# A change to a kernel

A Trainium2 kernel in raw Bass. Each change is traced through the code before it is run; then its result is given, and at the end why.

## The inputs

From the reference program:

~~~python
D_MODEL = 1024
BATCH = 1
SEQ = 1024
DEPTH = 1
DEC_BATCH = 1
DEC_SEQ = 32
PAST_LEN = 512
CHUNK = 64
D_PLE = 256
D_MIX = D_MODEL
D_A = D_MIX // 4
H_A = 4
GMLP_CHUNK = 128
D_B = D_MIX // 4
CONV_W = 3
D_C = D_MIX // 2
H_C = 4
DV_C = D_C // H_C
DK_C = DV_C // 2
GATE_RANK = 16
GATE_TAU = 16.0
D_FF = 2816
EPS = 1e-6
SPLIT_SIZES = (D_A, D_A, D_B, D_B, D_B, H_C * DK_C, H_C * DK_C, D_C, D_C, GATE_RANK)
P_TOT = sum(SPLIT_SIZES)
SPLIT_IDX = tuple(int(s) for s in np.cumsum(SPLIT_SIZES)[:-1])
kernel_name = "hybrid_streaming_gmlp_conv_gla_step"
_drawn_inputs = setup_inputs
def setup_inputs(seed: int = 0) -> dict:
    key = jax.random.key(seed)
    ks = jax.random.split(key, 32)
    def nrm(k, shape, scale=1.0):
        return jax.random.normal(k, shape, jnp.float32) * scale
    def gain(k, shape):
        return 1.0 + 0.05 * jax.random.normal(k, shape, jnp.float32)
    return {
        "x_prompt": nrm(ks[0], (BATCH, SEQ, D_MODEL)),
        "x_sample": nrm(ks[1], (DEC_BATCH, DEC_SEQ, D_MODEL)),
        "p_prompt": nrm(ks[2], (DEPTH, BATCH, SEQ, D_PLE)),
        "p_sample": nrm(ks[3], (DEPTH, DEC_BATCH, DEC_SEQ, D_PLE)),
        "state_conv": nrm(ks[4], (DEPTH, DEC_BATCH, CONV_W - 1, D_B)),
        "state_gla": nrm(ks[5], (DEPTH, DEC_BATCH, H_C, DK_C, DV_C), 0.5),
        "norm_ffn1": gain(ks[6], (DEPTH, D_MODEL)),
        "w_ffn1_gate": nrm(ks[7], (DEPTH, D_MODEL, D_FF), D_MODEL ** -0.5),
        "w_ffn1_up": nrm(ks[8], (DEPTH, D_MODEL, D_FF), D_MODEL ** -0.5),
        "w_ffn1_down": nrm(ks[9], (DEPTH, D_FF, D_MODEL), D_FF ** -0.5),
        "norm_mix": gain(ks[10], (DEPTH, D_MODEL)),
        "w_in": nrm(ks[11], (DEPTH, D_MODEL, P_TOT), D_MODEL ** -0.5),
        "w_s": nrm(ks[12], (DEPTH, H_A, GMLP_CHUNK, GMLP_CHUNK), GMLP_CHUNK ** -0.5),
        "b_s": 1.0 + 0.01 * jax.random.normal(ks[13], (DEPTH, H_A, GMLP_CHUNK), jnp.float32),
        "conv_w": nrm(ks[14], (DEPTH, CONV_W, D_B), CONV_W ** -0.5),
        "w_gate2": nrm(ks[15], (DEPTH, GATE_RANK, H_C * DK_C), GATE_RANK ** -0.5),
        "b_gate2": nrm(ks[16], (DEPTH, H_C * DK_C), 0.1),
        "gla_norm": gain(ks[17], (DEPTH, D_C)),
        "w_o": nrm(ks[18], (DEPTH, D_MIX, D_MODEL), D_MIX ** -0.5),
        "norm_ffn2": gain(ks[19], (DEPTH, D_MODEL)),
        "w_ffn2_gate": nrm(ks[20], (DEPTH, D_MODEL, D_FF), D_MODEL ** -0.5),
        "w_ffn2_up": nrm(ks[21], (DEPTH, D_MODEL, D_FF), D_MODEL ** -0.5),
        "w_ffn2_down": nrm(ks[22], (DEPTH, D_FF, D_MODEL), D_FF ** -0.5),
        "norm_ple": gain(ks[23], (DEPTH, D_MODEL)),
        "w_ple_gate": nrm(ks[24], (DEPTH, D_MODEL, D_MODEL), D_MODEL ** -0.5),
        "w_ple_proj": nrm(ks[25], (DEPTH, D_PLE, D_MODEL), D_PLE ** -0.5),
        "final_norm": gain(ks[26], (D_MODEL,)),
    }
def setup_inputs(seed=0):
    import zlib
    import numpy as np
    out = dict(_drawn_inputs(seed))
    spreads = {}
    factors = {'b_s': 8.0, 'gla_norm': 3.966, 'norm_ffn2': 3.879, 'norm_ple': 8.0}
    for name, (base, spread) in spreads.items():
        noise = np.random.default_rng([zlib.crc32(name.encode()), seed]).standard_normal(out[name].shape)
        drawn = base * np.exp(spread * noise) if base else spread * noise
        out[name] = __import__('jax').numpy.asarray(drawn.astype(out[name].dtype))
    for name, factor in factors.items():
        out[name] = (out[name] * factor).astype(out[name].dtype)
    return out
~~~

## The kernel

This version passes the check below. Parts that the changes do not touch are left out, as marked.

~~~python
from contextlib import ExitStack
import concourse.bass as bass
from concourse import mybir
P = 128
F32 = mybir.dt.float32
F32R = mybir.dt.float32r
ALU = mybir.AluOpType
ACT = mybir.ActivationFunctionType
def hybrid_trunk(nc, a, o):
    (y_prompt, y_sample, conv_prompt, gla_prompt, conv_sample, gla_sample, v_sample) = o
    depth, batch, seq, d_ple = a["p_prompt"].shape
    _, dec_batch, dec, d = a["x_sample"].shape[0:1] + a["x_sample"].shape[0:1] + a["x_sample"].shape[1:]
# ... lines 13 to 15 left out
    KT = d // P
    FT = ff // P
# ... lines 18 to 34 left out
    PAIRS = FT // 2
    KP = KT // 2
    HT, TQ = T // 2, T // 4
    assert FT % 2 == 0 and KT % 2 == 0 and TQ * 4 == T and 2 * TQ == HT
    NPROD = 7
# ... lines 40 to 43 left out
    UP_UNITS = 2 * PAIRS
    DOWN_UNITS = NQ * len(CHUNKS)
    UNITS = UP_UNITS + DOWN_UNITS
    assert UNITS % 2 == 0 and UP_UNITS % 2 == 0 and CHUNKS[-1][1] - CHUNKS[-1][0] < KP
    SET_A, SET_B = 0, 1
    uses = [0, 0]
    released = [[], []]
# ... lines 51 to 69 left out
    g_wo = [take((SET_A, SET_B)[j % 2]) for j in range(KT)]
    u_wo = [take_unit(g) for g in g_wo]
    g_gate = [take(SET_A) for _ in range(KT)]
    g_proj = [take(SET_B, counted=False) for _ in range(KT)]
# ... lines 74 to 85 left out
    def used_up(n):
        return done[n - 2]
    FIRST_PRODUCTS = 8
    FIRST_RING = (0, 1, 2, 6)
# ... lines 90 to 98 stand in the diff
    DRAINS = 4 * UP_UNITS + NPROD * DOWN_UNITS
    def drained(u, n, i=0):
        f, local = u // UNITS, u % UNITS
        if local < UP_UNITS:
            return DRAINS * f + 4 * local + n - 2 + 8 * i
        return DRAINS * f + 4 * UP_UNITS + NPROD * (local - UP_UNITS) + n - 2
    def gated(k, n, i=0):
        return 3 * k + n + 1 + 3 * i
    X_OP_AT = ({}, {})
    order = [(idx, m) for idx in (0, 1, 7, 5, 2, 3) for m in range(KP)] + [(4, None)]
    for n, (idx, only) in enumerate(order):
        for m in range(KP) if only is None else (only,):
            X_OP_AT[0][idx, m] = n + 1
    for m in range(KP):
# ... lines 113 to 124 stand in the diff
        if m < KP - 1:
            return KP + (KP - 1) * late + m + 1
        return KP + 2 * (KP - 1) + late + 1
    ctx = ExitStack()
    with ctx:
# ... lines 130 to 156 left out
        SPARE = RING + NPROD * 2 * KP * P * 4
# ... lines 158 to 168 left out
        sr = at("sr", [P, 4, HT], F32, SPARE + P)
        hq = at("hq", [P, NPROD, HT], F32, x_at + KT // 2 * T * 4)
# ... lines 171 to 258 left out
        prod = sem("prod")
        act_rd = sem("act_rd")
        dve_rd = sem("dve_rd")
        xop_hi = sem("xop_hi")
        xop_lo = sem("xop_lo")
# ... lines 264 to 267 left out
        t4_raw = sem("t4_raw")
        g_set = sem("g_set")
# ... lines 270 to 273 left out
        hop_out = sem("hop_out")
# ... lines 275 to 277 left out
        log_set = sem("log_set")
# ... lines 279 to 286 left out
        free = [sem("free_a"), sem("free_b")]
# ... lines 288 to 306 left out
        r_set = sem("r_set")
        spilled = sem("spilled")
# ... lines 309 to 405 left out
        def x_op_hi(f, idx):
            return op_hi[SLOT_OF[f][idx]]
        def x_op_lo(f, idx):
            return op_lo[SLOT_OF[f][idx]]
        def x_op_raw(f, idx):
            return op_raw[SLOT_OF[f][idx]]
# ... lines 412 to 526 left out
        def _(sp):
# ... lines 528 to 561 left out
            def ffn(f, wg, wu, wd):
# ... lines 563 to 670 left out
            for j in range(KT):
                load(u_ple[j], column_tile(a["w_ple_gate"], slice(j * P, j * P + P)))
                if j == 1:
# ... lines 674 to 677 left out
                    sp.wait_ge(prod, made(2 * UNITS - 1, 4))
# ... lines 679 to 690 left out
        def _(pool):
            def add_square(norm, j):
                pool.wait_ge(sq_set, KT * (norm - 1) + j + 1)
                if j > 1:
                    pool.wait_ge(sq_added, (KT - 1) * (norm - 1) + j - 1)
                pool.tensor_tensor(sum_of[norm][:], sum_of[norm][:], sq_of(norm, j)[:], ALU.add
                                   ).then_inc(sq_added, 1)
            def w_sums(u, i=0):
                npair = pairs_of(u)
# ... lines 700 to 707 stand in the diff
                                   ).then_inc(s_sum, 1)
                pool.wait_ge(s_sum, nth(4, u, 1, i))
                pool.tensor_tensor(wr_raw[2][:, m], wr_raw[3][:, m], w_block(u, 1, 1, npair), ALU.subtract
                                   ).then_inc(s_sum, 1)
                if not first:
                    pool.wait_ge(prod, made(u - 1, 4, i))
                if u == UNITS:
                    pool.wait_ge(w_lo, u_wo[-1] + 1)
                pool.tensor_tensor(wr_raw[4][:, m], w_block(u, 1, 1, npair), w_block(u, 2, 1, npair),
                                   ALU.subtract).then_inc(s_sum, 1)
                if not first:
                    pool.wait_ge(prod, made(u - 1, 5, i))
# ... lines 720 to 737 stand in the diff
            pool.memset(reset[:].rearrange("p (b n) -> p b n", n=dec)[:, 0:T // dec:L // dec, 0:1], 0.0
                        ).then_inc(reset_set, 1)
            for m, big in ((keep_hi, 3e38), (keep_lo, -3e38)):
                pool.memset(m[:], big).then_inc(mask_set, 1)
# ... lines 742 to 778 left out
            for c in range(2):
                pool.memset(zp[:, c, 0:2], 0.0)
                first = row_of["state_conv"] + c
# ... lines 782 to 804 left out
            y_b(1)
            for h in range(heads - 1):
                y_c(h)
# ... lines 808 to 814 stand in the diff
        @block.scalar
        def _(act):
            def split_hi(n, width=P):
# ... lines 818 to 820 left out
                if n == 0:
                    act.wait_ge(wop_lo, nth(NPROD, UNITS, 0))
                if n == u_ple[0]:
                    act.wait_ge(wop_lo, nth(NPROD, 2 * UNITS, 0))
                if width == rank:
                    act.activation(rank_parts(b, 0), rank_columns(b), ACT.Copy).then_inc(w_hi, 1)
                else:
                    act.activation(wh[b][:], staged(n)[:], ACT.Copy).then_inc(w_hi, 1)
# ... lines 829 to 861 left out
            def norm_log(norm):
                act.wait_ge(r_full, norm + 1)
                act.activation(r[:, seq:T], r_sample_of(norm), ACT.Ln, bias=eps[:])
                act.activation(r[:, 0:seq].rearrange("p (b n) -> p b n", b=2),
                               ps[:, r_banks(norm):r_banks(norm) + 2, :], ACT.Ln, bias=eps[:]).then_inc(log_set, 1)
            def norm_scale(norm):
                act.wait_ge(log_set, norm)
                act.activation(r[:], r[:], ACT.Exp, scale=-0.5).then_inc(r_set, 1)
            def w_op_hi(u, idx, i=0):
                npair = pairs_of(u)
                if idx in (0, 1, 6):
                    n, k = {0: (1, 1), 1: (1, 2), 6: (2, 2)}[idx]
                    wait_w_pair(act, u, n, i)
                    src = w_block(u, n, k, npair)
                else:
                    act.wait_ge(s_sum, nth(4, u, {3: 1, 2: 2, 4: 3, 5: 4}[idx], i))
                    src = wr_raw[idx][:, 0:npair]
                if u % UNITS > 0:
                    act.wait_ge(prod, made(u - 1, idx, i))
                act.activation(wr_hi[idx][:, 0:npair], src, ACT.Copy).then_inc(wop_hi, 1)
            def x_part_hi(f, idx, m):
                k, t = {0: (1, 1), 1: (2, 1), 5: (2, 2), 7: (1, 2)}[idx]
                act.activation(x_op_hi(f, idx)[:, m, :], x_block(k, t, m), ACT.Copy,
                               scale=gain(2 * f, 2 * m + k - 1)).then_inc(xop_hi, 1)
# ... lines 886 to 888 left out
            def t1_hi(f, m, n):
                act.wait_ge(t1_raw, n)
                act.activation(x_op_hi(f, 3)[:, m, :], x_op_raw(f, 3)[:, m, :], ACT.Copy,
                               scale=gain(2 * f, 2 * m)).then_inc(xop_hi, 1)
            def t2_hi(f, m):
                act.wait_ge(t2_raw, KP * f + m + 1)
                act.activation(x_op_hi(f, 2)[:, m, :], x_op_raw(f, 2)[:, m, :], ACT.Copy
                               ).then_inc(xop_hi, 1)
            def t3_late_hi(m):
                act.wait_ge(t3_raw, t3_at(1, m, True))
                act.activation(x_op_hi(1, 4)[:, m, :], x_op_raw(1, 4)[:, m, :], ACT.Copy).then_inc(xop_hi, 1)
            def p_hi_round(g):
                w = min(4 * P, T - 4 * P * g)
                act.wait_ge(p_full, g + 1)
                act.activation(hp_hi[:, :, 4 * P * g:4 * P * g + w], p_ps(g)[:, :, 0:w], ACT.Copy).then_inc(p_hi, 1)
# ... lines 904 to 912 stand in the diff
            def silu(q):
                act.activation(sr[:, q, :], sr[:, q, :], ACT.Silu).then_inc(silu_set, 1)
            def h_part_hi(u, n):
# ... lines 916 to 919 left out
                act.activation(x_op_hi(f, n)[:, 0:p1 - p0], x_op_raw(f, n)[:, KP - (p1 - p0):KP], ACT.Copy
                               ).then_inc(hop_hi, 1)
            def gate(f, it, i=0):
                u, k = UNITS * f + 2 * it, PAIRS * f + it
                act.wait_ge(h_set, 3 * (k - 1) + 1 + 3 * i)
                first_sum(u, 0, sr[:, 0, :], i)
# ... lines 926 to 928 left out
                first_sum(u, 2, sr[:, 1, :], i)
                first_sum(u, 3, sr[:, 2, :], i)
                act.wait_ge(g_set, gated(k, 1, i))
                silu(0)
# ... lines 933 to 935 left out
                act.wait_ge(g_set, gated(k, 2, i))
                silu(2)
                w_op_hi(u + 1, 5, i)
                act.wait_ge(g_set, gated(k, 3, i))
                silu(1)
# ... lines 941 to 950 stand in the diff
                silu(3)
                w_op_hi(u + 1, 1, i)
                if last:
                    h_part_hi(u + 1, 0)
                first_sum(u, 2, hq[:, 3, :], i)
                first_sum(u, 3, hq[:, 5, :], i)
# ... lines 957 to 968 left out
            def down(f, w):
# ... lines 970 to 972 left out
                for idx in (0, 1, 3, 2, 4, 5, 6):
# ... lines 974 to 985 left out
                    if before == NQ - 1:
                        if idx == 0:
                            act.wait_ge(dve_rd, drained(u, 0))
                            square(norm, KT - 4)
                            square(norm, KT - 3)
                            act.wait_ge(prod, made(u, 0))
                            for j in range(KP):
                                x_hi(norm, j)
                        elif idx == 1:
                            act.wait_ge(prod, made(u, 1))
                            x_hi(norm, KP)
                            x_hi(norm, KP + 1)
                        elif idx == 3:
                            split_hi(*((u_gl, rank) if f == 0 else (u_ple[0],)))
                        elif idx == 4:
                            split_hi(u_va[0] if f == 0 else u_ple[1])
                        elif idx == 5:
                            act.wait_ge(dve_rd, drained(u, 6))
                            x_hi(norm, KT - 2)
                            square(norm, KT - 2)
                        elif idx == 6:
                            act.wait_ge(dve_rd, drained(u, 7))
# ... lines 1008 to 1015 stand in the diff
                gate(f, PAIRS - 1)
# ... lines 1017 to 1040 stand in the diff
            def first_copy(q, at_product, n, t):
                act.wait_ge(prod, at_product)
                act.activation(two(sr[:, q, :]), first_result(n, t), ACT.Copy).then_inc(act_rd, 1)
            x_square(0)
# ... lines 1045 to 1050 left out
            for m in range(KP):
                x_part_hi(0, 0, m)
            first_hi(1)
            x_copy(5)
            for m in range(KP):
                x_part_hi(0, 1, m)
# ... lines 1057 to 1140 left out
            def mixers(p, e, w=P):
                t = 2 * p + e
                first = isinstance(t, int) and t == 0
# ... lines 1144 to 1245 left out
            for j in range(KT):
# ... lines 1247 to 1266 left out
                act.wait_ge(free[s], released[s][use])
                if j == KT - 2:
                    x_part_hi(1, 0, KP - 1)
# ... lines 1270 to 1275 left out
                if m < KP - 1:
                    x_part_hi(1, 0, m)
                x_part_hi(1, 1, m)
# ... lines 1279 to 1296 stand in the diff
                if j == 0:
                    act.wait_ge(p_lo, NROUND)
                if j > 1:
                    act.wait_ge(sq_summed, j - 1)
                act.activation(fin_acc[:] if j == 0 else fin_sq[:], x[:, j, :], ACT.Square, scale=float(d) ** -0.5)
                act.activation(x[:, j, :], x[:, j, :], ACT.Copy, scale=final_gain(j)).then_inc(sq_and_gain, 1)
            for j in range(KT):
                if j == 0:
# ... lines 1305 to 1308 left out
                    act.activation(wph[:, :, 0:P], wpst[:, :, 0:P], ACT.Copy).then_inc(wp_hi, 1)
                    p_hi_round(2)
                    norm_log(3)
                    norm_scale(3)
                elif j < KT - 1:
                    split_hi(u_ple[j + 1])
                if j == 0:
                    act.activation(wph[:, :, P:d], wpst[:, :, P:d], ACT.Copy).then_inc(wp_hi, 1)
# ... lines 1317 to 1373 left out
        def _(dve):
# ... lines 1375 to 1397 left out
            def add_square(norm, j):
                dve.wait_ge(sq_set, KT * (norm - 1) + j + 1)
                if j > 1:
                    dve.wait_ge(sq_added, (KT - 1) * (norm - 1) + j - 1)
                dve.tensor_tensor(sum_of[norm][:], sum_of[norm][:], sq_of(norm, j)[:], ALU.add
                                  ).then_inc(sq_added, 1)
# ... lines 1404 to 1407 left out
            def w_op_lo(u, idx, i=0):
                npair = pairs_of(u)
                m = slice(0, npair)
                dve.wait_ge(wop_hi, nth(NPROD, u, HI_AT[idx], i))
                if idx in (0, 1, 6):
                    n, k = {0: (1, 1), 1: (1, 2), 6: (2, 2)}[idx]
                    src = w_block(u, n, k, npair)
                else:
                    if idx in (2, 3):
                        dve.wait_ge(s_sum, nth(4, u, 4 if idx == 2 else 2, i))
                    src = wr_raw[idx][:, m]
                dve.tensor_tensor(wr_lo[idx][:, m], src, wr_hi[idx][:, m].bitcast(F32), ALU.subtract
                                  ).then_inc(wop_lo, 1)
            def w_sum(u, n, i=0):
                npair = pairs_of(u)
                m = slice(0, npair)
                wait_w_pair(dve, u, i=i)
                if n == 1:
                    dve.wait_ge(prod, made(u - 1, 3, i))
# ... lines 1427 to 1432 stand in the diff
                elif n == 3:
                    dve.wait_ge(prod, made(u - 1, 4, i))
                    dve.tensor_tensor(wr_raw[4][:, m], w_block(u, 1, 1, npair), w_block(u, 2, 1, npair),
                                      ALU.subtract).then_inc(s_sum, 1)
                else:
                    dve.wait_ge(prod, made(u - 1, 5, i))
                    dve.wait_ge(s_sum, nth(4, u, 2, i))
                    dve.tensor_tensor(wr_raw[5][:, m], w_block(u, 1, 2, npair), wr_raw[2][:, m], ALU.subtract
                                      ).then_inc(s_sum, 1)
            def x_part_lo(f, idx, m):
                k, t = {0: (1, 1), 1: (2, 1), 5: (2, 2), 7: (1, 2)}[idx]
                dve.wait_ge(xop_hi, X_OP_AT[f][idx, m])
                dve.scalar_tensor_tensor(x_op_lo(f, idx)[:, m, :], x_block(k, t, m),
                                         gain(2 * f, 2 * m + k - 1), x_op_hi(f, idx)[:, m, :].bitcast(F32),
                                         ALU.mult, ALU.subtract).then_inc(xop_lo, 1)
            def t1_sum(f, m0, m1):
                dve.tensor_tensor(x_op_raw(f, 3)[:, m0:m1, :], x_block(1, 2)[:, m0:m1], x_block(1, 1)[:, m0:m1],
                                  ALU.subtract).then_inc(t1_raw, 1)
# ... lines 1451 to 1455 left out
            def t3_late_sum(m):
                dve.wait_ge(y12_set, t3_at(1, m, True))
                dve.scalar_tensor_tensor(x_op_raw(1, 4)[:, m, :], x_block(2, 2, m), gain(2, 2 * m + 1),
                                         x_op_raw(1, 4)[:, m, :], ALU.mult, ALU.subtract).then_inc(t3_raw, 1)
# ... lines 1460 to 1464 left out
            def t2_lo(f, m):
# ... lines 1466 to 1468 left out
                dve.tensor_tensor(x_op_lo(f, 2)[:, m, :], x_op_raw(f, 2)[:, m, :],
                                  x_op_hi(f, 2)[:, m, :].bitcast(F32), ALU.subtract).then_inc(xop_lo, 1)
            def t1_lo(f, m):
                dve.wait_ge(xop_hi, X_OP_AT[f][3, m])
                dve.scalar_tensor_tensor(x_op_lo(f, 3)[:, m, :], x_op_raw(f, 3)[:, m, :], gain(2 * f, 2 * m),
                                         x_op_hi(f, 3)[:, m, :].bitcast(F32), ALU.mult, ALU.subtract
                                         ).then_inc(xop_lo, 1)
            def t3_late_lo(m):
                dve.wait_ge(xop_hi, X_OP_AT[1][4, m])
                dve.tensor_tensor(x_op_lo(1, 4)[:, m, :], x_op_raw(1, 4)[:, m, :],
                                  x_op_hi(1, 4)[:, m, :].bitcast(F32), ALU.subtract).then_inc(xop_lo, 1)
            def t4_first(m):
                dve.wait_ge(prod, FIRST_PRODUCTS - 1)
                dve.wait_ge(t2_raw, m + 1)
                dve.scalar_tensor_tensor(x_op_raw(0, 6)[:, m, :], x_block(2, 1, m), gain(0, 2 * m + 1),
                                         x_op_raw(0, 2)[:, m, :], ALU.mult, ALU.subtract).then_inc(t4_raw, 1)
            def t4_first_lo(m):
                dve.wait_ge(xop_hi, X_OP_AT[0][6, m])
                dve.tensor_tensor(x_op_lo(0, 6)[:, m:m + 2], x_op_raw(0, 6)[:, m:m + 2],
                                  x_op_hi(0, 6)[:, m:m + 2].bitcast(F32), ALU.subtract).then_inc(xop_lo, 1)
            def t4_pieces(f, m0, m1):
                for m in range(m0, m1):
                    dve.wait_ge(xop_hi, X_OP_AT[f][2, m])
# ... lines 1492 to 1511 stand in the diff
                dve.tensor_tensor(sr[:, q, :], sr[:, q, :], r_of(q), ALU.mult).then_inc(g_set, 1)
            def gate_last(u, i=0):
                dve.wait_ge(prod, made(u, 6, i))
                dve.tensor_tensor(two(sr[:, 3, :]), product_of(u, 6), two(r_of(3)), ALU.mult
                                  ).then_inc(dve_rd, 1)
            def silu_scaled(k, n, q, i=0):
                dve.wait_ge(silu_set, 4 * k + n + 4 * i)
                dve.tensor_tensor(sr[:, q, :], sr[:, q, :], r_of(q), ALU.mult).then_inc(sr_set, 1)
            def h_product(u, k, n, slot, q, i=0):
                dve.wait_ge(dve_rd, drained(u, n, i))
                dve.wait_ge(sr_set, 4 * k + n + 4 * i)
                dve.tensor_tensor(hq[:, slot, :], hq[:, slot, :], sr[:, q, :], ALU.mult).then_inc(h_set, 1)
            def h_part_lo(u, n, part=None):
# ... lines 1525 to 1531 left out
                dve.tensor_tensor(x_op_lo(f, n)[:, low], x_op_raw(f, n)[:, low],
                                  x_op_hi(f, n)[:, a:b].bitcast(F32), ALU.subtract).then_inc(hop_lo, 1)
# ... lines 1534 to 1555 left out
            def up(f, it, i=0, own_sums=True):
# ... lines 1557 to 1582 left out
            def h_sums(k, i=0):
                dve.wait_ge(h_set, 3 * k + 3 + 3 * i)
                dve.tensor_tensor(hq[:, 4, :], hq[:, 5, :], hq[:, 3, :], ALU.subtract).then_inc(t_set, 1)
                dve.wait_ge(t_set, 4 * k + 1 + 4 * i)
                dve.tensor_tensor(hq[:, 2, :], hq[:, 4, :], hq[:, 0, :], ALU.add).then_inc(t_set, 1)
                dve.tensor_tensor(hq[:, 3, :], hq[:, 3, :], hq[:, 0, :], ALU.subtract).then_inc(t_set, 1)
            def h_last(u, k, i=0):
                dve.wait_ge(prod, made(u, 6, i))
                dve.wait_ge(sr_set, 4 * k + 4 + 4 * i)
                dve.tensor_tensor(two(hq[:, 1, :]), product_of(u, 6), two(sr[:, 3, :]), ALU.mult
                                  ).then_inc(dve_rd, 1)
            def h_last_sum(u, k, i=0):
                dve.wait_ge(dve_rd, drained(u, 4, i))
                dve.wait_ge(t_set, 4 * k + 2 + 4 * i)
                dve.tensor_tensor(hq[:, 6, :], hq[:, 1, :], hq[:, 2, :], ALU.subtract).then_inc(t_set, 1)
# ... lines 1598 to 1675 left out
            def down(f, w):
# ... lines 1677 to 1686 left out
                for idx in range(NPROD):
# ... lines 1688 to 1707 left out
                    if last:
# ... lines 1709 to 1715 left out
                        elif idx == 4:
                            x_lo(norm, 2)
                        elif idx == 5:
                            split_lo(*((u_gl, rank) if f == 0 else (u_ple[0],)))
                            x_lo(norm, 3)
                if last:
# ... lines 1722 to 1725 left out
                    add_square(norm, KT - 2)
                    add_square(norm, KT - 1)
                elif w == DOWN_UNITS - 3:
                    add_square(norm, 1)
                elif w == DOWN_UNITS - 2:
# ... lines 1731 to 1758 stand in the diff
                gate(f, PAIRS - 1)
                last_up(f)
                for w in range(DOWN_UNITS):
                    down(f, w)
            def first_lo(n):
                dve.wait_ge(wop_hi, n + 1)
                ring = FIRST_RING[n]
                dve.tensor_tensor(wr_lo[ring][:], w_block(0, *FIRST_LEFT[n]), wr_hi[ring][:].bitcast(F32),
                                  ALU.subtract).then_inc(wop_lo, 1)
            def first_copy(q, at_product, n, t):
                dve.wait_ge(prod, at_product)
                dve.tensor_copy(two(sr[:, q, :]), first_result(n, t)).then_inc(dve_rd, 1)
            def first_scaled(q):
                dve.tensor_tensor(sr[:, q, :], sr[:, q, :], r_of(q), ALU.mult).then_inc(g_set, 1)
# ... lines 1773 to 1934 left out
            def mixers(p, e, w=P):
                t = 2 * p + e
                first = isinstance(t, int) and t == 0
# ... lines 1938 to 2062 left out
            for j in range(KT):
# ... lines 2064 to 2083 left out
                dve.tensor_tensor(blocks(x[:, j, :]), src, blocks(x[:, j, :]), ALU.add
                                  ).then_inc(free[g_wo[j][0]], 1)
                if j == KT - 2:
                    dve.wait_ge(free[g_wo[j][0]], released[g_wo[j][0]][g_wo[j][1]])
                    x_part_lo(1, 0, KP - 1)
# ... lines 2089 to 2091 left out
                dve.wait_ge(free[g_wo[j][0]], released[g_wo[j][0]][g_wo[j][1]])
                dve.wait_ge(free[g_wo[j - 1][0]], released[g_wo[j - 1][0]][g_wo[j - 1][1]])
                if m < KP - 1:
                    x_part_lo(1, 0, m)
                else:
                    for k in range(KP // 2, KP):
                        t1_lo(1, k)
                x_part_lo(1, 1, m)
# ... lines 2100 to 2117 stand in the diff
                cs = slice(4 * P * g, 4 * P * g + w)
                dve.wait_ge(p_hi, g + 1)
                dve.tensor_tensor(hp_lo[:, :, cs], p_ps(g)[:, :, 0:w], hp_hi[:, :, cs].bitcast(F32), ALU.subtract
                                  ).then_inc(p_lo, 1)
            def wp_part_lo(n, cs):
                dve.wait_ge(wp_hi, n + 1)
                dve.tensor_tensor(wpl[:, :, cs], wpst[:, :, cs], wph[:, :, cs].bitcast(F32), ALU.subtract
# ... lines 2125 to 2130 left out
            for j in range(KT):
                if j == 0:
# ... lines 2133 to 2138 left out
                    dve.wait_ge(r_set, 4)
# ... lines 2140 to 2220 left out
        def _(pe):
# ... lines 2222 to 2262 left out
            def norm_means(norm):
                if norm != 2:
                    pe.wait_ge(sq_lo_set, {1: 1, 3: 2}[norm])
                    pe.matmul(r_sample_of(norm), ones_r[:], sum_hi[norm][:, seq:T], start=True, stop=False)
                    pe.matmul(r_sample_of(norm), ones_r[:], sum_lo[norm][:, seq:T], start=False, stop=True)
                    split_means(sum_hi[norm], sum_lo[norm], r_banks(norm)).then_inc(r_full, 1)
                    return
                pe.wait_ge(sq_added, (KT - 1) * norm)
                pe.matmul(r_sample_of(norm), ones[:], sum_of[norm][:, seq:T], start=True, stop=True)
                means(sum_of[norm], r_banks(norm)).then_inc(r_full, 1)
# ... lines 2273 to 2278 left out
            def product(u, idx, i=0, ready=False, beside={}):
                f = u // UNITS
                npair = pairs_of(u)
                out = bank_of(u, idx)
                xh_, xl_ = x_op_hi(f, idx), x_op_lo(f, idx)
                pe.wait_ge(wop_lo, nth(NPROD, u, LO_AT[idx], i))
                for m in range(npair):
                    if ready:
                        pe.wait_ge(xop_lo, X_OP_AT[f][idx, m])
                    for w_, x_, n in ((wr_hi, xh_, m), (wr_hi, xl_, KP - npair + m), (wr_lo, xh_, m)):
                        for h in range(2):
                            last = pe.matmul(ps[:, out + h, 0:TQ], w_[idx][:, m, :],
                                             x_[:, n, h * TQ:h * TQ + TQ],
                                             start=idx in (0, 1, 3) and m == 0 and w_ is wr_hi and x_ is xh_,
                                             stop=m == npair - 1 and w_ is wr_lo,
                                             skip_group_check=idx not in (0, 1, 3))
                    if m == npair - 1:
                        last.then_inc(prod, 1)
                    if m in beside:
# ... lines 2298 to 2332 stand in the diff
                out = (0, 0, 4, 4, 0, 0, 2, 2)[n]
                ring, xh_, xl_ = FIRST_RING[left], x_op_hi(0, right), x_op_lo(0, right)
                pe.wait_ge(wop_lo, left + 1)
                for m in range(KP):
                    pe.wait_ge(xop_lo, X_OP_AT[0][right, m])
# ... lines 2338 to 2343 left out
                    if m == KP - 1:
                        last.then_inc(prod, 1)
                    if m in beside:
                        beside[m]()
            def first_unit():
# ... lines 2349 to 2353 left out
                pe.wait_ge(act_rd, 1)
# ... lines 2355 to 2375 left out
            def down_unit(f, w):
                u = UNITS * f + UP_UNITS + w
                for idx in range(NPROD):
                    if idx == 0:
                        pe.wait_ge(dve_rd, drained(u - 2, 4 if w < 2 else 7))
                    elif idx == 1:
                        pe.wait_ge(dve_rd, drained(u - 1, 1 if w == 0 else 2))
                    elif idx == 3:
                        pe.wait_ge(dve_rd, drained(u - 1, 3 if w == 0 else 6))
                    else:
                        pe.wait_ge(dve_rd, drained(u, {2: 1, 4: 3, 5: 4, 6: 5}[idx]))
# ... lines 2387 to 2392 left out
                    product(u, idx, beside=rest)
            def ffn(f):
                u = UNITS * f
                if f == 0:
# ... lines 2397 to 2404 stand in the diff
                up_unit(u + UP_UNITS - 2)
                up_unit(u + UP_UNITS - 1)
                for w in range(DOWN_UNITS):
                    down_unit(f, w)
# ... lines 2409 to 2470 left out
            def mixers(p, e, w=P):
                t = 2 * p + e
                first = isinstance(t, int) and t == 0
# ... lines 2474 to 2701 left out
~~~

## The check

Each version is built for the chip and then run in the instruction-level simulator with its race detector on. The run must end, and the outputs must be finite and agree with the reference within bounds. A version can fail by a data race, a semaphore race, a deadlock, NaN or inf, wrong values, a read of memory that it has not written, or a refusal by the build. The simulator fills memory that was never written with NaN and refuses most reads of bytes that still belong to an earlier tile. The race detector takes semaphore waits and drains, with what follows from them, as order. Queue order serves between TensorE's matmuls and transposes, except in the row-tile case below; on another engine it does not order a compute instruction's write after an earlier compute instruction's read, whatever the distance. It also counts as data races, when nothing orders them, two engines on one PSUM bank and 32-partition quadrant, reads included; two matmuls from different row tiles of one tiling mode into one bank and quadrant; and two Pool instructions in which different Q7 cores both read or both write the same 16 partitions, the cores being counted from each operand's start partition. A wait on an engine's compute instruction covers its earlier compute instructions. Most reads of SBUF or PSUM bytes last written under another tensor's name are refused, padding included.

## Change 1, to the kernel above

~~~diff
--- before.py
+++ after.py
@@ -90,9 +90,15 @@
     FIRST_LEFT = ((1, 1), (1, 2), (2, 1), (2, 2))
     FIRST_LAST = {0: 5, 1: 6, 2: 7, 3: 4, 4: 4, 5: 4, 6: 8}
     LESS = {NPROD: NPROD - 4, 3: 1, 4: 4}
+    ENTRY_AT = (0, 1, 3, 2, 5, 4, 8)
+    SECOND_AT = (-1, 0, 2, 3, 4, 5, 6)
     def made(u, idx, i=0):
         if u == 0:
             return FIRST_LAST[idx]
+        if u == UNITS and isinstance(i, int):
+            idx = ENTRY_AT[idx]
+        if u == UNITS + 1 and isinstance(i, int):
+            idx = SECOND_AT[idx]
         return NPROD * (u - 1) + FIRST_PRODUCTS + idx + 1 + 2 * NPROD * i
     def nth(per_unit, u, n, i=0):
         return per_unit * u + n - LESS[per_unit] + 2 * per_unit * i
@@ -113,12 +119,10 @@
         X_OP_AT[0][6, m] = len(order) + 1 + m // 2
     X_OPS_1 = len(order) + 2
     order = [(idx, m) for m in range(KP - 1) for idx in (0, 1, 2)]
-    order += [(0, KP - 1)] + [(3, m) for m in range(KP)] + [(1, KP - 1), (2, KP - 1)]
-    order += [(4, m) for m in range(KP)] + [(5, m) for m in range(KP)]
+    order += [(0, KP - 1)] + [(3, m) for m in range(KP)] + [(1, KP - 1), (5, 0), (5, 1), (2, KP - 1)]
+    order += [(5, m) for m in range(2, KP)] + [(4, m) for m in range(KP)] + [(6, m) for m in range(KP)]
     for n, key in enumerate(order):
         X_OP_AT[1][key] = X_OPS_1 + n + 1
-    for m in range(KP):
-        X_OP_AT[1][6, m] = X_OPS_1 + len(order) + 1
     def t3_at(f, m, late=False):
         if f == 0:
             return m + 1
@@ -700,8 +704,6 @@
                 m = slice(0, npair)
                 first = u % UNITS == 0
                 wait_w_pair(pool, u, i=i)
-                if u == UNITS + 1:
-                    pool.wait_ge(xop_lo, X_OP_AT[1][6, KP - 1])
                 if not first:
                     pool.wait_ge(prod, made(u - 1, 3, i))
                 pool.tensor_tensor(wr_raw[3][:, m], w_block(u, 2, 1, npair), w_block(u, 2, 2, npair), ALU.add
@@ -720,18 +722,12 @@
                 pool.wait_ge(s_sum, nth(4, u, 2, i))
                 pool.tensor_tensor(wr_raw[5][:, m], w_block(u, 1, 2, npair), wr_raw[2][:, m], ALU.subtract
                                    ).then_inc(s_sum, 1)
-            def ffn(f):
-                u = UNITS * f
-                if f > 0:
-                    w_sums(u + 1)
-                    w_sums(u + 2)
             pool.memset(ones[:], 1.0).then_inc(ones_set, 1)
             pool.memset(eps[:], EPS).then_inc(ones_set, 1)
             pool.memset(ident[:], 0.0).then_inc(ones_set, 1)
             pool.wait_ge(ones_set, 3)
             pool.affine_select(out=ident[:], in_=ident[:], compare_op=ALU.not_equal, fill=1.0, base=0,
                                pattern=[[-1, P]], channel_multiplier=1).then_inc(ones_set, 1)
-            ffn(0)
             pool.wait_ge(r_full, 2)
             pool.memset(reset[:], 1.0).then_inc(reset_set, 1)
             pool.wait_ge(reset_set, 1)
@@ -808,7 +804,6 @@
             pool.wait_ge(y_lo, KT)
             pool.wait_ge(state_out, 16 * N_STATE_OUT)
             w_sums(UNITS)
-            ffn(1)
             for j in range(KT - 1):
                 pool.wait_ge(ple_set, j + 1)
                 pool.tensor_tensor(x[:, j, :], x[:, j, :], h32[:], ALU.add).then_inc(x_added, 1)
@@ -904,9 +899,9 @@
             def t4_first_hi(m):
                 act.wait_ge(t4_raw, m + 2)
                 act.activation(x_op_hi(0, 6)[:, m:m + 2], x_op_raw(0, 6)[:, m:m + 2], ACT.Copy).then_inc(xop_hi, 1)
-            def t4_hi(f):
-                act.wait_ge(t4_raw, 2 * KP + 1)
-                act.activation(x_op_hi(f, 6)[:], x_op_raw(f, 6)[:], ACT.Copy).then_inc(xop_hi, 1)
+            def t4_hi(m):
+                act.wait_ge(t4_raw, 2 * KP + m + 1)
+                act.activation(x_op_hi(1, 6)[:, m, :], x_op_raw(1, 6)[:, m, :], ACT.Copy).then_inc(xop_hi, 1)
             def first_sum(u, idx, dst, i=0):
                 act.wait_ge(prod, made(u, idx, i))
                 act.activation(two(dst), product_of(u, idx), ACT.Copy).then_inc(act_rd, 1)
@@ -941,10 +936,7 @@
                 w_op_hi(u + 1, 6, i)
             def up(f, it, i=0, last=False):
                 u, k = UNITS * f + 2 * it + 1, PAIRS * f + it
-                if it == 0:
-                    act.wait_ge(spilled, 16 * (f * (KT + 1) + 1))
-                else:
-                    act.wait_ge(hop_out, 16 * k + 16 * i)
+                act.wait_ge(hop_out, 16 * k + 16 * i)
                 first_sum(u, 0, hq[:, 0, :], i)
                 w_op_hi(u + 1, 0, i)
                 act.wait_ge(dve_rd, drained(u - 1, 4, i))
@@ -1008,8 +1000,6 @@
                             x_hi(norm, KT - 1)
                             square(norm, KT - 1)
             def ffn_rest(f):
-                if f > 0:
-                    up(f, 0)
                 with act.Fori(0, PAIRS - 2) as i:
                     gate(f, 1, i)
                     up(f, 1, i)
@@ -1017,24 +1007,6 @@
                 up(f, PAIRS - 1, last=True)
                 for w in range(DOWN_UNITS):
                     down(f, w)
-            def first_gate_end(f):
-                u = UNITS * f
-                w_op_hi(u + 1, 0)
-                w_op_hi(u + 1, 1)
-                if f > 0:
-                    norm_log(2)
-                    norm_scale(2)
-                w_op_hi(u + 1, 3)
-                w_op_hi(u + 1, 2)
-                w_op_hi(u + 1, 4)
-                act.wait_ge(g_set, gated(PAIRS * f, 1))
-                silu(0)
-                w_op_hi(u + 1, 5)
-                act.wait_ge(g_set, gated(PAIRS * f, 2))
-                silu(2)
-                w_op_hi(u + 1, 6)
-                act.wait_ge(g_set, gated(PAIRS * f, 3))
-                silu(1)
             def first_hi(n):
                 act.wait_ge(w0_landed[n // 2], 16)
                 act.activation(wr_hi[FIRST_RING[n]][:], w_block(0, *FIRST_LEFT[n]), ACT.Copy).then_inc(wop_hi, 1)
@@ -1279,18 +1251,43 @@
                 if m < KP - 1:
                     y12(1, m, 2)
                 square(2, j)
+                if m == KP - 1:
+                    first_sum(UNITS, 0, sr[:, 0, :])
+                    x_part_hi(1, 5, 0)
+                    x_part_hi(1, 5, 1)
                 t2_hi(1, m)
-            first_sum(UNITS, 0, sr[:, 0, :])
+            x_part_hi(1, 5, 2)
+            x_part_hi(1, 5, 3)
+            first_sum(UNITS, 3, sr[:, 2, :])
             for m in range(KP):
                 t3_late_hi(m)
-            for m in range(KP):
-                x_part_hi(1, 5, m)
             first_sum(UNITS, 2, sr[:, 1, :])
-            first_sum(UNITS, 3, sr[:, 2, :])
             act.wait_ge(sq_added, (KT - 1) * 2)
             w_op_hi(UNITS, 6)
-            t4_hi(1)
-            first_gate_end(1)
+            w_op_hi(UNITS + 1, 0)
+            w_op_hi(UNITS + 1, 1)
+            norm_log(2)
+            norm_scale(2)
+            for m in range(KP):
+                t4_hi(m)
+            act.wait_ge(spilled, 16 * (KT + 2))
+            first_sum(UNITS + 1, 0, hq[:, 0, :])
+            for idx in (3, 2, 4, 5, 6):
+                w_op_hi(UNITS + 1, idx)
+            act.wait_ge(g_set, gated(PAIRS, 1))
+            silu(0)
+            first_sum(UNITS + 1, 2, hq[:, 3, :])
+            act.wait_ge(g_set, gated(PAIRS, 2))
+            silu(2)
+            act.wait_ge(g_set, gated(PAIRS, 3))
+            silu(1)
+            first_sum(UNITS + 1, 3, hq[:, 5, :])
+            w_op_hi(UNITS + 2, 0)
+            w_op_hi(UNITS + 2, 1)
+            act.wait_ge(dve_rd, drained(UNITS, 4))
+            silu(3)
+            for idx in (3, 2, 4, 5, 6):
+                w_op_hi(UNITS + 2, idx)
             ffn_rest(1)
             def final_square(j):
                 act.wait_ge(x_added, j + 1)
@@ -1427,6 +1424,8 @@
                     dve.tensor_tensor(wr_raw[3][:, m], w_block(u, 2, 1, npair), w_block(u, 2, 2, npair), ALU.add
                                       ).then_inc(s_sum, 1)
                 elif n == 2:
+                    if u == UNITS + 1:
+                        dve.wait_ge(prod, made(u - 1, 2))
                     dve.wait_ge(s_sum, nth(4, u, 1, i))
                     dve.tensor_tensor(wr_raw[2][:, m], wr_raw[3][:, m], w_block(u, 1, 1, npair), ALU.subtract
                                       ).then_inc(s_sum, 1)
@@ -1492,20 +1491,21 @@
                     dve.scalar_tensor_tensor(x_op_raw(f, 6)[:, m, :], x_block(2, 1, m), gain(2 * f, 2 * m + 1),
                                              x_op_hi(f, 2)[:, m, :].bitcast(F32), ALU.mult, ALU.subtract
                                              ).then_inc(t4_raw, 1)
-            def t4_sum(f):
-                dve.wait_ge(t4_raw, 2 * KP)
-                dve.wait_ge(xop_lo, X_OP_AT[f][2, KP - 1])
-                dve.tensor_tensor(x_op_raw(f, 6)[:], x_op_raw(f, 6)[:], x_op_lo(f, 2)[:].bitcast(F32),
-                                  ALU.subtract).then_inc(t4_raw, 1)
-            def t4_lo(f):
-                dve.wait_ge(xop_hi, X_OP_AT[f][6, 0])
-                dve.tensor_tensor(x_op_lo(f, 6)[:], x_op_raw(f, 6)[:], x_op_hi(f, 6)[:].bitcast(F32),
-                                  ALU.subtract).then_inc(xop_lo, 1)
+            def t4_sum(m):
+                dve.wait_ge(t4_raw, KP + m + 1)
+                dve.wait_ge(xop_lo, X_OP_AT[1][2, m])
+                dve.tensor_tensor(x_op_raw(1, 6)[:, m, :], x_op_raw(1, 6)[:, m, :],
+                                  x_op_lo(1, 2)[:, m, :].bitcast(F32), ALU.subtract).then_inc(t4_raw, 1)
+            def t4_lo(m):
+                dve.wait_ge(xop_hi, X_OP_AT[1][6, m])
+                dve.tensor_tensor(x_op_lo(1, 6)[:, m, :], x_op_raw(1, 6)[:, m, :],
+                                  x_op_hi(1, 6)[:, m, :].bitcast(F32), ALU.subtract).then_inc(xop_lo, 1)
             def r_of(q):
                 return r[:, 0:HT] if q in (0, 3) else r[:, HT:T]
             def second_sum(u, v, idx, first, i=0):
                 dve.wait_ge(prod, made(u, idx, i))
-                dve.wait_ge(act_rd, nth(3, v, {1: 1, 5: 2, 4: 3}[idx], i))
+                copied = {1: 1, 4: 2, 5: 3} if u == UNITS else {1: 1, 5: 2, 4: 3}
+                dve.wait_ge(act_rd, nth(3, v, copied[idx], i))
                 dve.tensor_tensor(two(first), product_of(u, idx), two(first), ALU.add).then_inc(dve_rd, 1)
             def gate_scaled(u, n, q, i=0):
                 dve.wait_ge(dve_rd, drained(u, n, i))
@@ -1731,28 +1731,54 @@
                     add_square(norm, 2)
                     add_product(u + 1, 0)
                     add_square(norm, 3)
-            def first_gate_end(f):
-                u, v, k = UNITS * f, UP_UNITS * f, PAIRS * f
+            def entry_end():
+                u, v, k = UNITS, UP_UNITS, PAIRS
+                t4_sum(0)
+                t4_sum(1)
                 second_sum(u, v, 4, sr[:, 2, :])
-                t4_lo(f)
-                w_op_lo(u + 1, 0)
-                w_op_lo(u + 1, 1)
+                second_sum(u, v, 5, sr[:, 1, :])
+                t4_sum(2)
+                t4_sum(3)
+                for n in (1, 2, 3):
+                    w_sum(u + 1, n)
+                for m in range(KP):
+                    t4_lo(m)
                 w_op_lo(u + 1, 3)
-                second_sum(u, v, 5, sr[:, 1, :])
                 w_op_lo(u + 1, 4)
-                dve.wait_ge(r_set, 2 * f + 1)
+                w_op_lo(u + 1, 2)
+                w_sum(u + 1, 4)
+                dve.wait_ge(r_set, 3)
                 gate_scaled(u, 1, 0)
+                w_op_lo(u + 1, 5)
                 gate_scaled(u, 2, 2)
                 gate_scaled(u, 3, 1)
-                w_op_lo(u + 1, 2)
-                w_op_lo(u + 1, 5)
                 gate_last(u)
+                w_op_lo(u + 1, 6)
+                second_sum(u + 1, v + 1, 1, hq[:, 0, :])
                 silu_scaled(k, 1, 0)
+                h_product(u + 1, k, 1, 0, 0)
+                w_op_lo(u + 2, 0)
+                w_op_lo(u + 2, 1)
+                w_sum(u + 2, 1)
                 silu_scaled(k, 2, 2)
-                w_op_lo(u + 1, 6)
+                silu_scaled(k, 3, 1)
+                second_sum(u + 1, v + 1, 4, hq[:, 5, :])
+                w_sum(u + 2, 2)
+                h_product(u + 1, k, 2, 5, 2)
+                w_sum(u + 2, 3)
+                w_op_lo(u + 2, 3)
+                silu_scaled(k, 4, 3)
+                w_sum(u + 2, 4)
+                w_op_lo(u + 2, 4)
+                w_op_lo(u + 2, 2)
+                second_sum(u + 1, v + 1, 5, hq[:, 3, :])
+                h_product(u + 1, k, 3, 3, 1)
+                w_op_lo(u + 2, 5)
+                h_sums(k)
+                h_last(u + 1, k)
+                w_op_lo(u + 2, 6)
+                h_last_sum(u + 1, k)
             def ffn_rest(f):
-                if f > 0:
-                    up(f, 0, own_sums=False)
                 with dve.Fori(0, PAIRS - 2) as i:
                     gate(f, 1, i)
                     up(f, 1, i)
@@ -2100,18 +2126,23 @@
                 t3_sum(1, m)
                 t2_sum(1, m)
                 if m == KP - 1:
-                    t3_late_sum(m)
+                    x_part_lo(1, 5, 0)
+                    x_part_lo(1, 5, 1)
                 t2_lo(1, m)
-                add_square(2, j)
+                if m < KP - 1:
+                    add_square(2, j)
+            x_part_lo(1, 5, 2)
+            x_part_lo(1, 5, 3)
+            t3_late_sum(KP - 1)
+            add_square(2, KT - 1)
             for m in range(KP):
                 t3_late_lo(m)
-            for m in range(KP):
-                x_part_lo(1, 5, m)
             second_sum(UNITS, UP_UNITS, 1, sr[:, 0, :])
+            w_op_lo(UNITS, 6)
+            w_op_lo(UNITS + 1, 0)
+            w_op_lo(UNITS + 1, 1)
             t4_pieces(1, 0, KP)
-            t4_sum(1)
-            w_op_lo(UNITS, 6)
-            first_gate_end(1)
+            entry_end()
             ffn_rest(1)
             def p_lo_round(g):
                 w = min(4 * P, T - 4 * P * g)
@@ -2298,35 +2329,43 @@
                         beside[m]()
             def up_unit(u, i=0):
                 v = up_before(u)
-                f = u // UNITS
-                local = u % UNITS
-                first = local == 0
-                if local > 1:
-                    pe.wait_ge(dve_rd, drained(u - 2, 4, i))
-                elif not first:
-                    pe.wait_ge(r_set, 2 * f + 1)
-                else:
-                    pe.wait_ge(free[SET_A], released[SET_A][g_wo[-2][1]])
-                product(u, 0, i, first)
-                if not first:
-                    pe.wait_ge(dve_rd, drained(u - 1, 1, i))
-                else:
-                    pe.wait_ge(free[SET_B], released[SET_B][g_wo[-1][1]])
-                product(u, 1, i, first)
+                pe.wait_ge(dve_rd, drained(u - 2, 4, i))
+                product(u, 0, i)
+                pe.wait_ge(dve_rd, drained(u - 1, 1, i))
+                product(u, 1, i)
+                up_unit_end(u, v, i)
+            def up_unit_end(u, v, i=0):
                 pe.wait_ge(act_rd, nth(3, v, 1, i))
-                product(u, 2, i, first)
-                if not first:
-                    pe.wait_ge(dve_rd, drained(u - 1, 3, i))
-                product(u, 3, i, first)
+                product(u, 2, i)
+                pe.wait_ge(dve_rd, drained(u - 1, 3, i))
+                product(u, 3, i)
                 pe.wait_ge(act_rd, nth(3, v, 2, i))
-                product(u, 4, i, first)
-                if first:
-                    pe.wait_ge(dve_rd, drained(u, 1))
-                    norm_means(2)
+                product(u, 4, i)
                 pe.wait_ge(act_rd, nth(3, v, 3, i))
-                product(u, 5, i, first)
+                product(u, 5, i)
                 pe.wait_ge(dve_rd, drained(u, 2, i))
-                product(u, 6, i, first)
+                product(u, 6, i)
+            def entry_units():
+                u, v = UNITS, UP_UNITS
+                pe.wait_ge(free[SET_A], released[SET_A][g_wo[-2][1]])
+                product(u, 0, ready=True)
+                pe.wait_ge(free[SET_B], released[SET_B][g_wo[-1][1]])
+                product(u, 1, ready=True)
+                product(u, 3, ready=True)
+                pe.wait_ge(act_rd, nth(3, v, 1))
+                product(u, 2, ready=True)
+                pe.wait_ge(act_rd, nth(3, v, 2))
+                product(u, 5, ready=True)
+                pe.wait_ge(dve_rd, drained(u, 1))
+                norm_means(2)
+                pe.wait_ge(act_rd, nth(3, v, 3))
+                product(u, 4, ready=True)
+                pe.wait_ge(log_set, 2)
+                product(u + 1, 0)
+                product(u + 1, 1)
+                pe.wait_ge(dve_rd, drained(u, 2))
+                product(u, 6, ready=True)
+                up_unit_end(u + 1, v + 1)
             def first_product(n, beside={}):
                 left = (0, 1, 2, 3)[n % 4]
                 right = (0, 1, 0, 1, 7, 5, 7, 5)[n]
@@ -2397,8 +2436,7 @@
                     first_unit()
                     second_unit()
                 else:
-                    up_unit(u)
-                    up_unit(u + 1)
+                    entry_units()
                 with pe.Fori(0, PAIRS - 2) as i:
                     up_unit(u + 2, i)
                     up_unit(u + 3, i)
~~~

### Trace

1. Hunks in order.
 - `ENTRY_AT`, `SECOND_AT`, `made`: `prod` targets of units UNITS (U) and U+1.
 - `X_OP_AT[1]`: counts of `xop_hi`/`xop_lo`; (5,0), (5,1) move up, (4,m) goes after 5, and 6 is split into four.
 - Pool `w_sums`: an `xop_lo` wait goes. Pool `ffn` and its calls go, so `w_sums(U+1)` and `w_sums(U+2)` leave Pool (`s_sum`, `wr_raw[2..5]`).
 - ACT `t4_hi(m)` per block; `up` loses its `it == 0` branch; `first_gate_end` goes; a written-out entry replaces it (`sr`, `hq`, `act_rd`, `wop_hi`, `silu_set`).
 - DVE `w_sum` n == 2: extra `prod` wait. `t4_sum(m)`, `t4_lo(m)` per block. `second_sum`: new `act_rd` map for U. `entry_end` replaces `first_gate_end` and `up(f, 0, own_sums=False)`. The loop tail is reordered.
 - PE: `up_unit` split, `entry_units` new, with U+1's products 0 and 1 ahead of U's product 6.

2. `prod` counts. Let B = 7(U−1)+8. PE issues U:0,1,3,2,5,4, then U+1:0,1, then U:6, then U+1:2..6. `ENTRY_AT` gives U idx 0→B+1, 1→B+2, 3→B+3, 2→B+4, 5→B+5, 4→B+6, 6→B+9. `SECOND_AT` gives U+1 idx 0→B+7+(−1)+1 = B+7, 1→B+8, 2→B+10, 6→B+14. All match the issue order.

3. X operand counts. For m = 3, ACT issues (0,3), the 3s, (1,3), (5,0), (5,1), (2,3), then (5,2), (5,3), the 4s and the 6s, which is the new `order`. The printed DVE lines follow it: `x_part_lo(1, 5, 0)`, `(1, 5, 1)`, `t2_lo(1, m)`, 5s, `t3_late_lo`, `t4_lo`. The keys number 9+1+4+1+2+1+2+4+4 = 28, four each for seven operands. Closed.

4. Does `t4_raw` still match? KP = 4. `t4_first` gives 4 and `t4_pieces(1, 0, KP)` brings it to 8. `t4_sum(m)` waits 5+m and raises it to 9+m, and `t4_hi(m)` waits `2 * KP + m + 1` = 9+m. It does.

5. PSUM accumulation. Product 2 waits for `act_rd` 1 (copy of 0), product 5 for 2 (copy of 3), and product 4 for 3 (copy of 2). ACT copies 0, 3, 2 in that order. The map `{1: 1, 4: 2, 5: 3}` pairs second_sum 4 with the copy of 3 in `sr[:, 2, :]`, and 5 with the copy of 2 in `sr[:, 1, :]`, as before. Product 6 waits `drained(u, 2)`, which is second_sum 4. Product 3 now follows product 1 directly, but both `free` waits precede it. Only products 0, 1 and 3 start a group.

6. Norm banks. `norm_means(2)` waits `drained(u, 1)`; U+1's product 0 waits `log_set` 2, set by the second `Ln`, the last PSUM reader of the norm. `norm_scale` touches only `r`. `r_banks` is left out. The old order also ran product 6 after these means, so a clearing of product 0's bank would have broken the passing version too.

7. Does ACT's write of `hq` meet readers of x, whose upper half it overlays? `act.wait_ge(spilled, 16 * (KT + 2))` keeps the old count of 16(KT+1+1). DVE's x reads in `t4_pieces` precede `t4_sum`, and ACT has waited for `t4_raw` up to 12 by then. Closed.

8. DVE entry, first part. `t4_sum(0)`, `t4_sum(1)`, then second_sum 4 (`prod` B+6, needing no operand 6) and second_sum 5 (B+5). PE can reach B+6: operands 4 and 5 are ready, `sq_added` is 14 and `act_rd` is 3. No cycle here. U's product 5 also needed Pool's fourth sum, so Pool's four `s_sum` increments precede DVE's first one for U+1.

9. Sums of U+1. `LESS[4]` is 4, so `nth(4, u, n)` = 4u+n−4. After Pool's `w_sums(UNITS)`, `s_sum` is 4U. `for n in (1, 2, 3): w_sum(u + 1, n)` waits B+3, the added `made(u - 1, 2)` = B+4, and B+6, all reachable. Each call increments once, so `s_sum` reaches 4U+3.

10. Next come `t4_lo(m)`, fed by ACT's `t4_hi(m)`, then `w_op_lo(u + 1, 3)`. That waits `s_sum` at `nth(4, U+1, 2)` = 4U+2: passed. ACT's `w_op_hi(U+1, 3)`, `2` and `4` need sums 1, 2 and 3: 4U+1, 4U+2, 4U+3, passed. Before those, `first_sum(UNITS + 1, 0, ...)` needs B+7; PE gets it from `wop_lo` for (U+1,0), which DVE did before `t4_pieces`. `w_op_lo(u + 1, 4)` passes.

11. `w_op_lo(u + 1, 2)` comes next. Its code is `if idx in (2, 3): dve.wait_ge(s_sum, nth(4, u, 4 if idx == 2 else 2, i))`. For idx 2 and u = U+1 it waits for 4(U+1)+4−4 = 4U+4, while `s_sum` stands at 4U+3. The missing increment is `w_sum(u + 1, 4)`, the very next line on the same DVE queue.

12. Can another engine supply that increment? `s_sum` is raised in Pool's `w_sums` and DVE's `w_sum`. Pool's `w_sums(u + 1)` sat in the removed `ffn`; the printed Pool tail runs only `w_sums(UNITS)`, already counted in 4U. ACT only waits on `s_sum`. In the old version Pool made the four sums of U+1, so the same DVE wait could be met. Nothing printed supplies it now. DVE waits on its own later instruction.

13. Is the U+2 part the same? There the order is `w_sum(u + 2, 4)`, `w_op_lo(u + 2, 4)`, `w_op_lo(u + 2, 2)`, so the fourth sum precedes the wait. Only the U+1 part has the inverted pair.

14. What the others do: ACT needs the same count for `w_op_hi(U+1, 5)`, which waits `nth(4, U+1, 4)`, and stops too. PE may finish U's product 6, then stalls in U+1 for want of `wop_lo`. The Trainium skill, in "Debugging Trainium Hangs", names an unsatisfiable set of semaphore waits as a cause of a hang; this is one.

15. Weighing. The self-wait at `w_op_lo(u + 1, 2)` is met on every schedule. The counts, banks and overlays checked before it close, so no earlier certain fault precedes it. The forecast is a deadlock on the Vector queue in the second FFN's entry.

Verdict before the run: it deadlocks (chance of passing: 3 in 100).

### Result

The version deadlocked.

~~~text
DeadlockException: Deadlock detected!
simulate(): machine quiescent with 48 timeline(s) still parked — deadlock:
  core 0 I-11331: parked on SemWait { wait: SyncWait { sync_type: semaphore, id: 106, ant_name: Some("wop_lo"), wait_mode: sem_ge_imm, wait_value: Some(247), wait_reg: None }, receive_overhead_ns: 29 }
  core 0 I-11348
~~~

## Trying a fix

Step 11 found this fault. The parked `wop_lo` wait for 247 is likely PE's for U+1's product 2, as LO_AT and UNITS are left out; the message is cut after I-11348. DVE's fourth sum must precede `w_op_lo(u + 1, 2)`, as in U+2.

~~~diff
--- before.py
+++ after.py
@@ -1746,6 +1746,6 @@
                 w_op_lo(u + 1, 3)
                 w_op_lo(u + 1, 4)
+                w_sum(u + 1, 4)
                 w_op_lo(u + 1, 2)
-                w_sum(u + 1, 4)
                 dve.wait_ge(r_set, 3)
                 gate_scaled(u, 1, 0)
~~~

`w_sum(u + 1, 4)` needs `prod` B+5 and the second sum, both already reached, so `s_sum` rises to 4U+4 before `w_op_lo(u + 1, 2)` waits for it. ACT's `w_op_hi(U+1, 5)` is released too, and the low-operand order stays 0, 1, 3, 4, 2, 5, 6. The rest of the entry, traced from the printed lines, has no further cycle. What remains is a race or a count in left-out code, which the deadlock could have hidden. Chance of passing: 77 in 100.

The patched version passed the check.

The run confirms that the swapped pair was the fault that stopped this version, and that nothing it hid fails the check; the patched version was not run on a chip. The patch cures the fault: it reorders two Vector calls, adds no wait and gives up no part of the change. Reading the parked wait as PE's U+1 product 2 remains an inference: `UNITS` itself is printed, but `LO_AT`, and the `NQ` and `CHUNKS` behind `UNITS`, are left out.

## Why change 1 failed

The deciding rule comes from the code: an in-order queue cannot pass a wait when an increment that it needs comes only from a later instruction on that queue. Before the change, Pool's `ffn` made U+1's sums on another queue, so the Vector wait could be met. The Trainium skill, in its PSUM page, calls the VectorE queue strict FIFO, so a chip would hang too; not run there.

The trace in hindsight. Steps 11 and 12 decided it, and step 13 showed in U+2 the fourth sum ahead of the wait, as the patched version has it in U+1. Step 14 also foresaw PE stalling in U+1 for want of `wop_lo`; the message fits that, if the parked wait is read as above.

Step 3's place for the 3s on the Scalar queue and step 6's `r_banks` rested on left-out lines. The patched version passes with the reordered counts, banks and overlays of steps 2 to 10 unchanged, which settles those doubts for the simulator's check only.

To carry over. When work that raises a semaphore moves onto the queue of an engine that also waits for it, count the semaphore at each wait in that queue's program order and confirm that every increment which the wait needs and no other queue supplies stands before it.
